# A change to a kernel

A Trainium2 kernel in raw Bass. Each change is traced through the code before it is run; then its result is given, and at the end why.

## The inputs

From the reference program:

~~~python
D_MODEL = 1024
BATCH = 1
SEQ = 256
DEPTH = 1
CHUNK = 64
Q_BLOCK = 128
MEM_LEN = 256
MEM_HEADS = 4
MEM_DIM = D_MODEL // MEM_HEADS
FOX_DIM = 64
FOX_W = D_MODEL // 4
FOX_HEADS = FOX_W // FOX_DIM
DIFF_QK_DIM = 32
DIFF_V_DIM = 2 * DIFF_QK_DIM
DIFF_W = D_MODEL // 4
DIFF_HEADS = DIFF_W // DIFF_V_DIM
HGRN_DIM = 128
HGRN_W = D_MODEL - FOX_W - DIFF_W
HGRN_HEADS = HGRN_W // HGRN_DIM
MIX_W = FOX_W + DIFF_W + HGRN_W
IN_SIZES = (FOX_W, FOX_W, FOX_W, FOX_HEADS, DIFF_W, DIFF_W, DIFF_W, HGRN_W, HGRN_W, HGRN_W, HGRN_W)
IN_W = sum(IN_SIZES)
N_EXPERTS = 16
N_GROUPS = 4
EXPERTS_PER_GROUP = N_EXPERTS // N_GROUPS
TOP_K = 2
EXPERT_FF = D_MODEL // 2
ALPHA = (2 * DEPTH) ** 0.25
BETA = (8 * DEPTH) ** -0.25
LN_EPS = 1e-5
DEPTH_2 = 2
HEAD_DIM = 64
N_SLOTS = D_MODEL // HEAD_DIM
A_HEADS = 8
A_LATENT = 128
IDX_HEADS = 8
IDX_DIM = 64
A_TOPK_MAX = 256
B_HEADS = 8
B_KV_HEADS = 2
B_WINDOW = 128
C_HEADS = 16
C_KV_HEADS = 2
CMP_BLOCK = 32
CMP_STRIDE = 16
SLC_BLOCK = 64
def setup_inputs(seed=0):
    out = dict(first_inputs(seed))
    for name, value in second_inputs(seed + 1).items():
        if name != "x":
            out[name + "_2"] = value
    return out
def setup_inputs(seed=0):
    import zlib
    import numpy as np
    out = dict(_drawn_inputs(seed))
    spreads = {}
    factors = {'lam_k2': 8.0,
     'diff_norm_g': 2.829,
     'hgrn_norm_g': 3.123,
     'ev_ckv_gain_2': 8.0,
     'ev_sinks_2': 64.0,
     'od_pe_k_2': 27.071,
     'od_pe_v_2': 4.287}
    for name, (base, spread) in spreads.items():
        noise = np.random.default_rng([zlib.crc32(name.encode()), seed]).standard_normal(out[name].shape)
        drawn = base * np.exp(spread * noise) if base else spread * noise
        out[name] = jnp.asarray(drawn.astype(out[name].dtype))
    for name, factor in factors.items():
        out[name] = (out[name] * factor).astype(out[name].dtype)
    return out
~~~

## The kernel

This version passes the check below. Parts that the changes do not touch are left out, as marked.

~~~python
import math
from contextlib import ExitStack
import numpy as np
import concourse.bass as bass
from concourse import mybir
ALU = mybir.AluOpType
ACT = mybir.ActivationFunctionType
AX = mybir.AxisListType
F32 = mybir.dt.float32
R32 = mybir.dt.float32r
P = 128
T = 256
TT = T // P
D = 1024
KT = D // P
COLS = 256
# ... lines 17 to 22 left out
EPS = 1e-5
# ... lines 24 to 33 left out
N_CMP = 15
# ... lines 35 to 38 left out
def shape_constants():
# ... lines 40 to 65 left out
    at, off = {}, 0
    for name, a in parts:
        at[name] = (off, a.shape[1])
# ... lines 69 to 82 left out
    rows = np.stack([onehot(dist, dist >= 0), onehot(dist, (dist >= 0) & (dist < 128)), onehot(fwd, fwd >= 0)], 1)
# ... lines 84 to 86 left out
class Layer:
# ... lines 88 to 116 left out
    def adds(self, r, u, k):
# ... lines 118 to 124 left out
class Tally:
    def __init__(self, eng, sem):
        self.eng, self.sem, self.n = eng, sem, 0
    def did(self, ins):
        ins.then_inc(self.sem, 1)
        self.n += 1
    def wait(self):
        self.eng.wait_ge(self.sem, self.n)
def two_block_kernel(nc, I, out):
    ctx = ExitStack()
    with ctx:
        def sb(name, shape):
            return ctx.enter_context(nc.sbuf_tensor(name, shape, F32))[tuple(slice(None) for _ in shape)]
# ... lines 138 to 142 left out
        def sem(name):
            return ctx.enter_context(nc.semaphore(name))
# ... lines 145 to 154 left out
        S, S_r = sb_rounded("S", [P, 3, TT, T])
# ... lines 156 to 210 left out
        halves_mem, halves_hT, halves_yT = (hT_r, Region(0, arena_r).get(KT, T)), (yT_r, memT_r), (hT_r, memT_r)
        xa_kv = [(kv[:, 0:1024].rearrange("p (j t) -> p j t", j=4), kv[:, 1024:2048].rearrange("p (t c) -> p t c", t=TT))
                 for kv in (mv[:].rearrange("p a b -> p (a b)"), mkT[:].rearrange("p a b -> p (a b)"))]
        acc_of = {"moe1": Region(2560).get(TT, D), "moe2": Region(9728).get(TT, D)}
# ... lines 215 to 273 left out
        stats, mvar, veps, std, rstd = tiny(TT, 4, 6), tiny(TT, 2), tiny(TT), tiny(TT), tiny(TT)
# ... lines 275 to 297 left out
        F = [ctx.enter_context(nc.psum_tensor(f"psF{i}", [P, 512], F32)) for i in range(4)]
        B = [ctx.enter_context(nc.psum_tensor(f"psB{i}", [P, 512], F32)) for i in range(4)]
        def pair(bank, w=T):
            return bank[:, 0:2 * w].rearrange("p (a b) -> p a b", a=2)
        x_in, mem_in, mem2_in = sem("x_in"), sem("mem_in"), sem("mem2_in")
        eye_in = sem("identity_in")
        weights_high, weights_low = sem("weights_high"), sem("weights_low")
        inputs_high, inputs_low = sem("inputs_high"), sem("inputs_low")
        consts_in, params_in, table_in = sem("consts_in"), sem("params_in"), sem("table_in")
        late_params_in = sem("late_params_in")
        gb_in = sem("gb_in")
        w_in = [sem(f"weights_in{i}") for i in range(RING)]
        out_stored = sem("out_stored")
        rows_out, rows_back = sem("bias_rows_out"), sem("bias_rows_back")
        set_up = sem("set_up")
        part_used = sem("compress_part_used")
# ... lines 314 to 319 stand in the diff
        dve_step, act_step, pool_step = sem("dve_step"), sem("act_step"), sem("pool_step")
        gu_ready, sg_ready, hid_ready = sem("gate_up_ready"), sem("silu_ready"), sem("hidden_ready")
        y_ready, y_added = sem("y_ready"), sem("y_added")
        to_act, from_act = sem("dve_to_act"), sem("act_to_dve")
        logf_ready = sem("log_forget_ready")
        squares_ready, y_normed = sem("squares_ready"), sem("y_normed")
        latents_ready, penalty_ready = sem("latents_ready"), sem("penalty_ready")
        dense_hi, dense_lo = sem("dense_high"), sem("dense_low")
        dense_hi_down, dense_lo_down = sem("dense_high_down"), sem("dense_low_down")
        tokens_hi, tokens_lo, hid_parted = sem("tokens_high"), sem("tokens_low"), sem("hidden_parted")
        tokens_ready, cmp_ready = sem("compressed_tokens_ready"), sem("compressed_probs_ready")
        idx_used = sem("indexer_product_used")
        hg_arg, hg_exp, hg_w = sem("level_argument"), sem("level_decay"), sem("level_operands")
        hg_scores, hg_masked, hg_pv = sem("level_scores"), sem("level_masked"), sem("level_pv")
        layers = {"moe1": Layer("moe1", ("w1", "w3", "w2"), 2, E1, FF1, False),
                  "moe2": Layer("moe2", ("moe_w_gate_2", "moe_w_up_2", "moe_w_down_2"), 1, E2, FF2, True)}
        for name, layer in layers.items():
            layer.q = {k: sem(f"{name}_{k}") for k in (
# ... lines 338 to 340 left out
            layer.q["w_in"] = [sem(f"{name}_weights_in{i}") for i in range(layer.ring)]
        chosen_ready, counted = sem("experts_chosen"), sem("experts_counted")
# ... lines 343 to 352 left out
        def chunk(src, kt=KT, w=COLS, split=False):
# ... lines 354 to 372 left out
        adds = []
        turned_by_halves = []
        def unit(stage, kind, args, dest, func=ACT.Copy, scale=1.0):
# ... lines 376 to 384 left out
        def add_span(stage):
            n = [i for i, u in enumerate(adds) if u[0] == stage]
            return n[0], n[-1] + 1
        bank_of = {}
        bank_free = {}
        def transposes(stage, src, dst, norm=None):
            u0 = len(units)
# ... lines 392 to 397 left out
        def project(stage, kind, x, src, dest, c0, n, func=ACT.Copy, scale=1.0, plain=0):
# ... lines 399 to 402 left out
        def residual(stage, src, kt=KT):
# ... lines 404 to 595 left out
        def diff_map(j, c):
            rows = slice(32 * (2 * (j % 2) + c), 32 * (2 * (j % 2) + c) + 32)
# ... lines 598 to 663 left out
        G, U, Y, Z = F[0], F[1], B[0:2], [F[2], F[3], B[2], B[3]]
# ... lines 665 to 685 left out
        def _(sp):
            sp.dma_start(mem_tok, I["mem"][0].rearrange("(t p) d -> p t d", p=P)).then_inc(mem_in, 16)
            sp.dma_start(eye, I["const_wide"][:, EYE]).then_inc(eye_in, 16)
            def load(c):
# ... lines 690 to 692 left out
                for row, n, at, src in pieces:
                    _, a, w = src.shape
# ... lines 695 to 794 left out
            for name in ("moe1", "dense", "moe2"):
# ... lines 796 to 798 left out
                if name == "dense":
                    _, steps, before = phases["dense"]
# ... lines 801 to 812 left out
        def _(pool):
# ... lines 814 to 854 left out
            pool.wait_ge(proj_saved, saved("mem1 values") - 1)
            load_gb(0)
            pool.wait_ge(proj_saved, saved("bias rows"))
# ... lines 858 to 879 left out
            pool.wait_ge(normed_half, 3 * 4)
# ... lines 881 to 884 left out
            pool.wait_ge(o_saved, groups_end("mix2"))
            hankel_rows(list(range(8, 16)), 0, hankel)
            load_gb(5)
            first, steps, _ = phases["dense"]
# ... lines 889 to 914 left out
        def _(pe):
            mm = nc.tensor.matmul
            def weights(c):
                pe.wait_ge(w_in[slot_of[c]], ready_at[c])
                _, kt, w = chunks[c]
# ... lines 920 to 923 left out
            def product(bank, x_hi_, x_lo_, w_hi_, w_lo_, start, stop, open_groups=False):
                x1, x2, w1, w2 = (v.bitcast(R32) for v in (x_hi_, x_lo_, w_hi_, w_lo_))
                mm(bank, x1, w1, start=start, stop=False, skip_group_check=open_groups)
                mm(bank, x1, w2, start=False, stop=False, skip_group_check=open_groups)
                return mm(bank, x2, w1, start=False, stop=stop, skip_group_check=open_groups)
# ... lines 929 to 935 left out
            def split_weights(c):
                pe.wait_ge(weights_low, split_no[c] + 1)
                _, kt, w = chunks[c]
                return (x[:, slot, 0:kt * w].rearrange("p (a n) -> p a n", a=kt)
                        for x, slot in ((ring_r, hi_slot[c]), (ring_r, slot_of[c])))
            def emit(u):
                stage, kind, args, dest, _, _ = units[u]
# ... lines 943 to 949 left out
                if kind == "T" and args[1] in split_no and u in behind_norm:
                    whi, wlo = split_weights(args[1])
                    for a in input_pairs[of][1]:
                        for j in range(2):
                            cols = slice(P * j, P * j + P)
# ... lines 955 to 959 left out
                elif kind == "T" and args[1] in split_no:
                    whi, wlo = split_weights(args[1])
                    for j in range(2):
                        cols = slice(P * j, P * j + P)
# ... lines 964 to 967 left out
                elif kind == "tok" and args[1] in split_no:
                    whi, wlo = split_weights(args[1])
                    for t in range(TT):
                        rows = slice(P * t, P * t + P)
# ... lines 972 to 975 left out
                elif kind == "T":
                    x, c, kt, w, _, _ = args
# ... lines 978 to 997 left out
                elif kind == "tr":
                    src, j0, _ = args
# ... lines 1000 to 1033 left out
                elif kind == "sumsq":
                    lhs, sq, _ = args
# ... lines 1036 to 1066 left out
                elif kind == "join":
                    rows = slice(64 * args[0], 64 * args[0] + 18)
# ... lines 1069 to 1087 left out
            def turn_normed(norm):
                u0 = turned_by_halves[norm][1]
                for t in range(TT):
                    pe.wait_ge(normed_half, 3 * norm + t + 1)
                    for u in range(u0, u0 + 4):
                        if t == 0 and u < u0 + 2:
                            pe.wait_ge(proj_saved, u - 1)
                        if t == 1 and u == u0 + 2:
                            pe.wait_ge(normed_half, 3 * norm + 3)
                        src, j0, _ = units[u][2]
# ... lines 1098 to 1102 left out
            def add(stage, early=0):
                a0, a1 = add_span(stage)
                ks = [2 * pair_ + b for pair_ in input_pairs[stage][1] for b in range(2)]
                def some(a, mine):
                    _, c, _, _ = adds[a]
# ... lines 1108 to 1120 stand in the diff
                        pe.wait_ge(res_added, a - 3)
                    if early and a == a0:
                        some(a, ks[:early])
                        some(a + 1, ks[:early])
                    some(a, ks[early:] if a < a0 + 2 else ks).then_inc(res_ready, 1)
# ... lines 1126 to 1155 left out
            def values(bundle):
                for m in bundle:
# ... lines 1158 to 1161 left out
                    if mp.get("compressed") is not None:
                        j = mp["compressed"]
                        rows = slice(32 * (j // 2 % 4), 32 * (j // 2 % 4) + N_CMP)
# ... lines 1165 to 1229 left out
            def expert_steps(name):
                first, steps, before = phases[name]
                def gate_up(i, par, more):
                    for f in range(2):
                        n = 2 * (before + par) + f
                        pe.wait_ge(hid_ready, i * 4 + (n + 1))
                        for part in range(2):
# ... lines 1237 to 1239 left out
                            for k in range(KT):
                                cols = slice(P * f, P * f + P)
# ... lines 1242 to 1246 left out
                def down(i, par):
# ... lines 1248 to 1251 left out
                    for j in range(4):
                        t, c = j // 2, j % 2
                        pe.wait_ge(y_added, i * 8 + (4 * s + j + 1))
                        for f in range(2):
                            n, rows, cols = (2 * s + f) % 4, slice(P * t, P * t + P), slice(512 * c, 512 * c + 512)
# ... lines 1257 to 1264 left out
            def routed_round(layer, r):
                q, per, units_, group = layer.q, layer.per, layer.units, layer.group
                steps_done, units_done = r * layer.n, r * units_
                def rows(g):
# ... lines 1269 to 1293 left out
                def down(u, s, n, where, next_rows=None):
# ... lines 1295 to 1297 left out
                    for j in range(2):
# ... lines 1299 to 1301 left out
                        for f in range(2):
                            ff, first_, last_ = 2 * j + f, s == 0 and j == 0 and f == 0, s == per - 1 and j == 1 and f == 1
                            for c in range(2):
                                cols = slice(512 * c, 512 * c + 512)
# ... lines 1306 to 1319 left out
                def gather(u, spare):
                    buf = u % 3 if per == 1 else 0
                    pe.wait_ge(q["picked"], units_done + u + 1)
                    if spare is not None:
                        pe.wait_ge(q["added"], spare)
                    for a in range(2):
                        cols = slice(512 * a, 512 * a + 512)
                        for t in range(TT):
                            for x in (h_hi, h_lo):
                                ins = mm(Z[2 + a][:, :], pick_r[:, buf, t, :].bitcast(R32), x[:, t, cols].bitcast(R32),
                                         start=(t == 0 and x is h_hi), stop=(t == TT - 1 and x is h_lo))
                        ins.then_inc(q["gathered"], 1)
                def turn_rows(u):
                    rows_ = xg_rows1 if per == 1 else xg_rows2
                    for a in range(2):
                        pe.wait_ge(q["rows_saved"], (units_done + u) * 2 + 2)
                        for k in range(4):
                            kk = 4 * a + k
                            cols = slice(kk, None, KT) if per == 1 else slice(P * kk, P * kk + P)
# ... lines 1339 to 1362 left out
                def step(u, s, begin, end):
# ... lines 1364 to 1372 left out
                    behind = u - 1 if s == 1 or per == 1 else None
                    scattered = per == 1 and (isinstance(u, int) and u >= 2) or per > 1 and s == 1 and not begin
                    if not begins:
                        if s == 2:
                            pe.wait_ge(q["added"], layer.adds(r, u, 0))
                        elif per == 1 and (u >= 2 or not (isinstance(r, int) and r == 0)):
                            pe.wait_ge(q["added"], layer.adds(r, u - 2, 0))
# ... lines 1380 to 1386 left out
                    if per == 1 and not begin or per > 1 and s == 1:
                        mine = u if per > 1 else u - 1
                        if scattered:
                            pe.wait_ge(q["added"], layer.adds(r, out_of, 1))
# ... lines 1391 to 1404 left out
                if per == 1:
                    pe.wait_ge(q["added"], layer.adds(r, units_ - 2, 0))
                turn(layer.n)
                if per == 1:
                    pe.wait_ge(q["turned_act"], steps_done + layer.n)
                    scatter(units_ - 2)
                    pe.wait_ge(q["added"], layer.adds(r, units_ - 2, 1))
                    marks(units_ - 1)
                down(units_ - 1, per - 1, layer.n, "last")
                if per == 1:
                    pe.wait_ge(q["added"], layer.adds(r, units_ - 1, 0))
                scatter(units_ - 1)
                pe.wait_ge(q["added"], layer.adds(r, units_, 0))
# ... lines 1418 to 1437 left out
            pe.wait_ge(proj_saved, saved("forget sums"))
# ... lines 1439 to 1459 left out
            pe.wait_ge(counted, 1)
# ... lines 1461 to 1463 left out
            pe.wait_ge(proj_saved, saved("mem2 transposed"))
            run("mem2 keys and values")
            for i in range(2):
                turn_normed(3 * i + 3)
                if i == 0:
# ... lines 1469 to 1472 left out
                    pe.wait_ge(proj_saved, saved("mix2"))
# ... lines 1474 to 1480 left out
                    pe.wait_ge(proj_saved, saved("latent keys"))
# ... lines 1482 to 1485 left out
                else:
# ... lines 1487 to 1499 left out
                    for t in range(TT):
                        a = add_span("compressed logits")[0] + t
                        pe.wait_ge(res_added, a - 3)
# ... lines 1503 to 1505 left out
                        last.then_inc(res_ready, 1)
# ... lines 1507 to 1523 left out
                if i == 1:
# ... lines 1525 to 1528 left out
                    pe.wait_ge(counted, 2)
# ... lines 1530 to 1533 left out
        def _(act):
            step = Tally(act, act_step)
            asked = [0]
            ap_ = nc.scalar.activation
            def request():
                asked[0] += 1
                act.wait_ge(to_act, asked[0])
            def answer(ins):
                ins.then_inc(from_act, 1)
# ... lines 1543 to 1548 stand in the diff
                    _, kt, w = chunks[c]
                    act.wait_ge(w_in[slot_of[c]], ready_at[c])
                    if hi_before[c] is not None:
                        act.wait_ge(*freed[hi_before[c]])
                    ap_(ring_r[:, hi_slot[c], 0:kt * w].bitcast(R32), ring[:, slot_of[c], 0:kt * w], ACT.Copy)\
                        .then_inc(weights_high, 1)
# ... lines 1555 to 1560 left out
            def feed_last(stage):
                weight_highs(adds[add_span(stage)[1] - 1][1])
            def save_one(u):
                save_unit(u)
                if chunk_done(u) is not None:
                    weight_highs(chunk_done(u))
            def save(stage, later=0):
                u0, u1 = span(stage)
                for u in range(u0, u1 - later):
                    save_one(u)
                for u in range(u1 - later, u1):
# ... lines 1572 to 1580 stand in the diff
                    bank = proj_bank(u)
                    act.wait_ge(proj_ready, u + 1)
                    if kind == "tr" and args[2] is not None:
                        for j in range(2):
                            col = slice(args[1] + j, args[1] + j + 1)
                            ins = ap_(dest[:, j, :], bank[:, T * j:T * j + T], ACT.Identity,
# ... lines 1587 to 1625 left out
                    elif kind == "kc":
                        for b in range(2):
                            rows = slice(64 * b, 64 * b + 64)
# ... lines 1629 to 1675 left out
            def expert_steps(name):
                first, steps, before = phases[name]
                def one(i, par, more):
                    dense_high(i, par, 2)
                    for f in range(2):
# ... lines 1681 to 1683 left out
                        ap_(sg[:, n % 2], F[n % 4][:, 0:T], ACT.Silu).then_inc(sg_ready, 1)
# ... lines 1685 to 1696 left out
            def part_tokens(layer, alpha):
                act.wait_ge(ln_done, 3 if layer.name == "moe1" else 9)
                ap_(acc_of[layer.name], h[:], ACT.Copy, scale=alpha).then_inc(layer.q["added"], CREDIT)
                ap_(h_hi.bitcast(R32), h[:], ACT.Copy).then_inc(layer.q["tokens_act"], 1)
            def routed_round(layer, r):
# ... lines 1702 to 1718 left out
                def rows(u):
# ... lines 1720 to 1723 left out
                def slots(u):
                    for a in range(2 if layer.split else 1):
                        act.wait_ge(q["slots_ready"], (units_done + u) * 2 + (a + 1))
                        src, cut = Z[2 + a][:, :].rearrange("p (k s) -> p k s", k=4), slice(4 * a, 4 * a + 4)
# ... lines 1728 to 1827 left out
            part_tokens(layers["moe1"], ALPHA1)
            save("compressed bias")
            save("count1")
            act.wait_ge(counted, 1)
            routed_layer(layers["moe1"])
            save("mem2 transposed")
            first_highs("mem2 keys and values")
            root()
            save("mem2 keys and values", later=2)
# ... lines 1837 to 1843 stand in the diff
                    save("mix2")
                    save("bias tiles ahead of the indexer")
                    request()
                    answer(ap_(cstd, css, ACT.Sqrt))
                    save("indexer")
                    save("bias tiles behind the indexer")
                    save("mix2b")
                    save("latent queries")
                    save("latent keys")
                    attend("mix2")
                    save("latent out")
                else:
# ... lines 1856 to 1864 left out
                    keys = span("mix3 keys")
                    save_one(keys[0])
                    request()
                    pc = Pc.rearrange("p r t j n -> p (r t j) n")[:, :, 0:N_CMP]
                    answer(ap_(pc, pc, ACT.Exp))
                    for u in range(keys[0] + 1, keys[1]):
                        save_one(u)
                    save("compressed probs")
                    attend("mix3")
                feed(f"out{i + 2}")
# ... lines 1875 to 1881 stand in the diff
                attend(f"xa{i}")
                feed(f"xa{i} out")
                if i == 0:
# ... lines 1885 to 1891 stand in the diff
                    request()
                    e = route[:, 16:32]
                    answer(ap_(e, e, ACT.Exp))
                    part_tokens(layers["moe2"], ALPHA2)
                    save("count2")
                    act.wait_ge(counted, 2)
# ... lines 1898 to 1904 left out
        def _(dve):
# ... lines 1906 to 1908 left out
            def ask(ins):
                ins.then_inc(to_act, 1)
                answered[0] += 1
            def answer():
                dve.wait_ge(from_act, answered[0])
            def do(ins):
                step.did(ins)
                step.wait()
            norms = [0]
            def sums(src, j):
                for t in range(TT):
                    ins = V.bn_stats(stats[:, t, j, :], src[:, t, COLS * j:COLS * j + COLS])
                return ins
            lows = [0]
            def weight_lows(x):
                for c in halves_after(lows[0], x):
                    _, kt, w = chunks[c]
                    dve.wait_ge(weights_high, split_no[c] + 1)
                    raw = ring[:, slot_of[c], 0:kt * w]
                    V.tensor_tensor(ring_r[:, slot_of[c], 0:kt * w].bitcast(R32), raw, ring_r[:, hi_slot[c], 0:kt * w],
                                    ALU.subtract).then_inc(weights_low, 1)
                    lows[0] += 1
            def first_lows(stage):
                weight_lows(units[span(stage)[0]][2][1] - 1)
            def lows_through(stage, later=0):
                for u in range(span(stage)[0], span(stage)[1] - later):
                    if chunk_done(u) is not None:
                        weight_lows(chunk_done(u))
            def last_low(stage):
                weight_lows(adds[add_span(stage)[1] - 1][1])
            def input_pair(stage, i, x, halves_):
                first, order = input_pairs[stage]
                cut = slice(2 * order[i], 2 * order[i] + 2)
                hi_, lo_ = halves_
                V.tensor_copy(hi_[:, cut].bitcast(R32), x[:, cut]).then_inc(inputs_high, 1)
                dve.wait_ge(inputs_high, first + i + 1)
                V.tensor_tensor(lo_[:, cut].bitcast(R32), x[:, cut], hi_[:, cut], ALU.subtract).then_inc(inputs_low, 1)
# ... lines 1946 to 1952 left out
            def last_norm():
                for t in range(TT):
                    for j in range(D // COLS):
                        ins = V.bn_stats(stats[:, t, j, :], acc_of["moe2"][:, t, COLS * j:COLS * j + COLS])
                    do(ins)
                    do(V.bn_aggr(mvar[:, t, :], stats[:, t].rearrange("p a b -> p (a b)")))
                    ask(V.tensor_scalar(veps[:, t:t + 1], mvar[:, t, 1:2], EPS, None, ALU.add))
                    dve.wait_ge(gb_in, 32 * (norms[0] + 1))
                    V.scalar_tensor_tensor(out=h[:, t], in0=acc_of["moe2"][:, t], scalar=mvar[:, t, 0:1], in1=gb[:, 0],
                                           op0=ALU.subtract, op1=ALU.mult)
                    answer()
# ... lines 1964 to 1986 stand in the diff
                    inputs_turned(stage, f"ln{n} transposed", hT, halves_hT)
                if behind is not None:
                    behind()
                dve.wait_ge(gb_in, 32 * (n + 1))
                dve.wait_ge(normed_half, 3 * n + 3)
                dve.wait_ge(proj_saved, saved(f"ln{n} transposed"))
                for t in range(TT):
                    ins = V.scalar_tensor_tensor(out=h[:, t], in0=h[:, t], scalar=alpha, in1=gb[:, 0], op0=ALU.mult,
                                                 op1=ALU.mult) if alpha else V.tensor_tensor(h[:, t], h[:, t], gb[:, 0], ALU.mult)
                do(ins)
                for t in range(TT):
                    ins = V.scalar_tensor_tensor(out=h[:, t], in0=gb[:, 1], scalar=alpha, in1=h[:, t], op0=ALU.mult,
# ... lines 1999 to 2018 stand in the diff
                    bank = pair(F[mp["at"] % 4])
                    dve.wait_ge(logits_ready, m + 1)
                    if "mask" not in mp:
                        V.tensor_reduce(nmx[:, n], bank, AX.X, ALU.max, negate=True).then_inc(max_ready, 1)
                        continue
# ... lines 2024 to 2101 left out
            def place(sel, gates, n_exp, n):
# ... lines 2103 to 2116 left out
                V.tensor_scalar(crowded[:, n - 1:n], top, layer.slots + 0.5, None, ALU.is_gt).then_inc(counted, 1)
                dve.wait_ge(counted, n)
# ... lines 2119 to 2160 left out
            def dense_tokens():
                for a in range(4):
                    cut = slice(2 * a, 2 * a + 2)
                    dve.wait_ge(proj_saved, span("ln5 transposed")[0] + a + 1)
                    V.tensor_copy(x_hi[:, cut].bitcast(R32), hT[:, cut]).then_inc(tokens_hi, 1)
# ... lines 2166 to 2169 left out
            def expert_steps(name):
# ... lines 2171 to 2184 left out
                def gather(i, par, half=None):
                    s = before + par
                    for j in range(4) if half is None else (2 * half, 2 * half + 1):
                        t, c = j // 2, j % 2
                        dve.wait_ge(y_ready, i * 8 + (4 * s + j + 1))
                        dve.wait_ge(y_added, i * 8 + (4 * s + j + 1))
                        hs = h[:, t, 512 * c:512 * c + 512]
                        V.scalar_tensor_tensor(out=hs, in0=B[j][:, :], scalar=1.0, in1=hs, op0=ALU.mult,
                                               op1=ALU.add).then_inc(y_added, 1)
                def gather_or_end(i, par):
                    if not (isinstance(i, int) and i == (steps - 1) // 2):
                        gather(i, par)
                per_step_pair(nc.vector.Fori, steps, hidden, gather_or_end)
                first_lows("mix3")
                s, i = before, (steps - 1) // 2
                def sums_of(t):
                    for c in range(2):
                        done = i * 8 + (4 * s + 2 * t + c + 1)
                        dve.wait_ge(y_added, done + CREDIT)
# ... lines 2204 to 2213 stand in the diff
            def routed_round(layer, r):
                q, per, units_, group = layer.q, layer.per, layer.units, layer.group
                steps_done, units_done = r * layer.n, r * units_
                iota = const("iota")
                def past(semaphore, value):
# ... lines 2219 to 2233 left out
                def turned(n):
                    dve.wait_ge(q["turned_act"], steps_done + n)
                    V.tensor_tensor(hiddenT_lo.bitcast(R32), Z[0][:, :].rearrange("p (f s) -> p f s", f=4), hiddenT_hi,
                                    ALU.subtract).then_inc(q["turned_dve"], 1)
                def slots(u):
                    if layer.split:
                        for a in range(2):
                            cut = slice(4 * a, 4 * a + 4)
                            dve.wait_ge(q["slots_act"], (units_done + u) * 2 + (a + 1))
                            V.tensor_tensor(xgT_lo[:, cut].bitcast(R32), Z[2 + a][:, :].rearrange("p (k s) -> p k s", k=4),
                                            xgT_hi[:, cut], ALU.subtract).then_inc(q["slots_dve"], 1)
# ... lines 2245 to 2255 left out
                def y_low(u):
                    for c in range(2):
                        dve.wait_ge(q["y_act"], (units_done + u) * 2 + (c + 1))
                        V.scalar_tensor_tensor(out=halves_y[layer.name][1][:, c].bitcast(R32), in0=Y[c][:, :], scalar=gate_slot[:, 0:1],
                                               in1=halves_y[layer.name][0][:, c], op0=ALU.mult, op1=ALU.subtract).then_inc(q["y_dve"], 1)
                def scattered(u):
                    for k, (t, c) in enumerate(((0, 0), (0, 1), (1, 0), (1, 1))):
                        dve.wait_ge(q["scattered"], (units_done + u) * 4 + (k + 1))
                        dve.wait_ge(q["added"], layer.adds(r, u, k - 3))
                        part = acc_of[layer.name][:, t, 512 * c:512 * c + 512]
                        V.tensor_tensor(part, part, Z[(1 + k) % 4][:, :], ALU.add).then_inc(q["added"], 1)
# ... lines 2267 to 2300 left out
                if not (isinstance(r, int) and r == 0):
                    V.tensor_scalar(route_slot, route_slot, -1.0 * layer.slots, None, ALU.add).then_inc(q["shifted"], 1)
# ... lines 2303 to 2323 left out
                dve.wait_ge(q["added"], layer.adds(r, units_, 0))
# ... lines 2325 to 2328 left out
            V.memset(eps, EPS).then_inc(y_added, CREDIT)
            inputs_turned("mem1 keys", "mem1 transposed", memT, halves_mem)
            first_lows("mem1 keys")
            lows_through("mem1 keys")
            def params():
                lows_through("mem1 values")
                dve.wait_ge(params_in, 16 * N_PARAMS)
                for a in range(2):
                    ins = V.tensor_tensor(lamp[:, a], lamv[:, 2 * a], lamv[:, 2 * a + 1], ALU.mult)
                do(ins)
                ask(V.tensor_reduce(lams, lamp, AX.X, ALU.add))
# ... lines 2340 to 2346 stand in the diff
                if chunk_done(u) is not None:
                    weight_lows(chunk_done(u))
                if u == forget:
                    dve.wait_ge(proj_saved, forget)
                    do(V.tensor_tensor(ffx, ffx, foxb.unsqueeze(1).broadcast_to([P, TT, FOX_H]), ALU.add))
                    ask(V.scalar_tensor_tensor(out=flat(ffa), in0=flat(ffx), scalar=-1.0, in1=flat(ffx), op0=ALU.mult,
                                               op1=ALU.max))
                    ask(V.scalar_tensor_tensor(out=flat(bcT), in0=flat(hfT), scalar=-1.0, in1=flat(hfT), op0=ALU.mult,
# ... lines 2355 to 2369 left out
            def level_argument(lv):
                b = LEVELS[lv]
                cut = lambda x: x.rearrange("p h t -> p (h t)").rearrange("p (n a b) -> p n a b", a=2, b=b)
# ... lines 2373 to 2377 left out
                V.tensor_tensor(dst[:, :, 1, :], src[:, :, 1, :], ref, ALU.subtract).then_inc(hg_arg, 1)
# ... lines 2379 to 2382 left out
            dve.wait_ge(proj_saved, saved("forget sums"))
            attend("mix1")
            dve.wait_ge(o_saved, groups_end("mix1"))
# ... lines 2386 to 2414 left out
            for a in range(2):
# ... lines 2416 to 2421 left out
                input_pair("out1", 2 + a, yT, halves_yT)
            add("out1", ALPHA1)
            layer_norm(stage="mem1 queries", behind=lambda: last_low("out1"))
            lows_through("mem1 queries")
            attend("mem1", "mem1 out", [0, 1, 2, 3])
            add("mem1 out", ALPHA1)
            layer_norm()
            route1()
# ... lines 2430 to 2436 stand in the diff
                if i == 0:
                    dve.wait_ge(proj_saved, saved("mix2"))
                    for t in range(TT):
                        do(V.tensor_tensor_reduce(out=work[:, t, 0:P], in0=ckv[:, t], in1=ckv[:, t], scale=1.0,
                                                  scalar=0.0, op0=ALU.mult, op1=ALU.add, accum_out=css[:, t:t + 1]))
                    ask(V.tensor_scalar(css, css, 1.0 / P, EPS, ALU.mult, ALU.add))
                    answer()
                    do(V.reciprocal(crstd, cstd))
# ... lines 2445 to 2474 left out
                else:
# ... lines 2476 to 2480 left out
                    for t in range(TT):
                        a = add_span("compressed logits")[0] + t
                        dve.wait_ge(res_ready, a + 1)
                        V.tensor_tensor(Pc[:, :, t, :, 0:N_CMP],
                                        F[a % 4][:, 0:256].rearrange("p (j r n) -> p r j n", r=2, n=16)[:, :, :, 0:N_CMP],
                                        bcmp[:, :, t, :, 0:N_CMP], ALU.add).then_inc(res_added, 1)
                    dve.wait_ge(res_added, add_span("compressed logits")[1])
# ... lines 2488 to 2533 left out
        self.tensor, self.at = tensor, at
# ... lines 2535 to 2538 left out
def kernel(**inputs):
# ... lines 2540 to 2545 left out
    for name, a in named.items():
        a = np.ascontiguousarray(a)
        arrays[f"in_{name}_dram"] = a
        args[name] = nc.dram_tensor(f"in_{name}_dram", a.shape, mybir.dt.from_np(a.dtype), kind="ExternalInput").ap()
# ... lines 2550 to 2553 left out
~~~

## The check

Each version is built for the chip and then run in the instruction-level simulator with its race detector on. The run must end, and the outputs must be finite and agree with the reference within bounds. A version can fail by a data race, a semaphore race, a deadlock, NaN or inf, wrong values, a read of memory that it has not written, or a refusal by the build. The simulator fills memory that was never written with NaN and refuses most reads of bytes that still belong to an earlier tile.

## Change 1, to the kernel above

~~~diff
--- before.py
+++ after.py
@@ -314,6 +314,7 @@
         ln_done, normed_half = sem("ln_done"), sem("normed_half_ready")
         proj_ready, proj_saved = sem("proj_ready"), sem("proj_saved")
         res_ready, res_added = sem("res_ready"), sem("res_added")
+        res_half = sem("res_first_half_ready")
         logits_ready, max_ready = sem("logits_ready"), sem("max_ready")
         exp_ready, probs_ready = sem("exp_ready"), sem("probs_ready")
         pt_ready, pt_saved, pv_done, o_saved = sem("pt_ready"), sem("pt_saved"), sem("pv_done"), sem("o_saved")
@@ -1108,13 +1109,18 @@
                     bank = F[a % 4]
                     whi, wlo = split_weights(c)
                     for t in range(TT):
-                        rows = slice(P * t, P * t + P)
+                        rows, at = slice(P * t, P * t + P), COLS * t
+                        if a == a1 - 1 and t == 1:
+                            pe.wait_ge(res_added, a1 - 3)
+                            bank, at = F[a1 % 4], 0
                         for k in mine:
                             pair_ready(stage, k)
                             both = bool(early) and a < a0 + 2
-                            last = product(bank[:, COLS * t:COLS * t + COLS], halves_yT[0][:, k, rows],
+                            last = product(bank[:, at:at + COLS], halves_yT[0][:, k, rows],
                                            halves_yT[1][:, k, rows], whi[:, k, :], wlo[:, k, :],
                                            k == ks[0] and not (both and t), k == ks[-1], both)
+                        if a == a1 - 1 and t == 0:
+                            last.then_inc(res_half, 1)
                     return last
                 for a in range(a0, a1):
                     if a >= 4:
@@ -1543,6 +1549,9 @@
             def root():
                 request()
                 answer(ap_(std, veps, ACT.Sqrt))
+            def half_root(t):
+                request()
+                answer(ap_(std[:, t:t + 1], veps[:, t:t + 1], ACT.Sqrt))
             highs = [0]
             def weight_highs(x):
                 for c in halves_after(highs[0], x):
@@ -1572,9 +1581,10 @@
                     save_unit(u)
             def root_between(stage):
                 u0, u1 = span(stage)
+                half_root(0)
                 for u in range(u0, u1):
-                    if u == u0 + 2:
-                        root()
+                    if u == u0 + 1:
+                        half_root(1)
                     save_one(u)
             def save_unit(u):
                     _, kind, args, dest, func, scale = units[u]
@@ -1837,7 +1847,8 @@
             for i in range(2):
                 if i == 1:
                     first_highs("mix3")
-                    root()
+                    half_root(0)
+                    half_root(1)
                 save(f"ln{3 * i + 3} transposed")
                 if i == 0:
                     weight_highs(last_chunk("mem2 keys and values"))
@@ -1875,7 +1886,8 @@
                 if i == 0:
                     root_between("bias tiles again")
                 else:
-                    root()
+                    half_root(0)
+                    half_root(1)
                 feed_last(f"out{i + 2}")
                 save(f"ln{3 * i + 4} transposed")
                 save(f"xa{i} queries")
@@ -1885,7 +1897,8 @@
                     dense_high(0, 0, 0)
                     root_between("last bias tiles")
                 else:
-                    root()
+                    half_root(0)
+                    half_root(1)
                 save(f"ln{3 * i + 5} transposed")
                 if i == 1:
                     save("router2")
@@ -1964,23 +1977,31 @@
                     do(V.reciprocal(rstd[:, t:t + 1], std[:, t:t + 1]))
                     V.scalar_tensor_tensor(out=h[:, t], in0=h[:, t], scalar=rstd[:, t:t + 1], in1=gb[:, 1],
                                            op0=ALU.mult, op1=ALU.add).then_inc(ln_done, 1)
-            def layer_norm(src=None, counted=True, ahead=None, stage=None, behind=None, alpha=None):
-                src = h if src is None else src
+            def scale_normed(src, t, cut):
+                V.tensor_scalar(h[:, t, cut], src[:, t, cut], mvar[:, t, 0:1], rstd[:, t:t + 1],
+                                ALU.subtract, ALU.mult).then_inc(normed_half, 1)
+            def norm_half(t):
+                do(V.bn_aggr(mvar[:, t, :], stats[:, t].rearrange("p a b -> p (a b)")))
+                ask(V.tensor_scalar(veps[:, t:t + 1], mvar[:, t, 1:2], EPS, None, ALU.add))
+                answer()
+                do(V.reciprocal(rstd[:, t:t + 1], std[:, t:t + 1]))
+                for cut in (slice(0, D),) if t == 0 else (slice(0, D // 2), slice(D // 2, D)):
+                    scale_normed(h, t, cut)
+            def layer_norm(src=None, ahead=None, stage=None, behind=None, alpha=None):
                 n = norms[0]
                 norms[0] += 1
-                if not counted:
+                if src is not None:
                     for j in range(D // COLS):
                         ins = sums(src, j)
                     do(ins)
-                for t in range(TT):
-                    ins = V.bn_aggr(mvar[:, t, :], stats[:, t].rearrange("p a b -> p (a b)"))
-                do(ins)
-                ask(V.tensor_scalar(veps, mvar[:, :, 1], EPS, None, ALU.add))
-                answer()
-                do(V.reciprocal(rstd, std))
-                for t, cut in ((0, slice(0, D)), (1, slice(0, D // 2)), (1, slice(D // 2, D))):
-                    V.tensor_scalar(h[:, t, cut], src[:, t, cut], mvar[:, t, 0:1], rstd[:, t:t + 1],
-                                    ALU.subtract, ALU.mult).then_inc(normed_half, 1)
+                    for t in range(TT):
+                        ins = V.bn_aggr(mvar[:, t, :], stats[:, t].rearrange("p a b -> p (a b)"))
+                    do(ins)
+                    ask(V.tensor_scalar(veps, mvar[:, :, 1], EPS, None, ALU.add))
+                    answer()
+                    do(V.reciprocal(rstd, std))
+                    for t, cut in ((0, slice(0, D)), (1, slice(0, D // 2)), (1, slice(D // 2, D))):
+                        scale_normed(src, t, cut)
                 if ahead is not None:
                     ahead()
                 if stage is not None:
@@ -1999,20 +2020,39 @@
                                                  op1=ALU.add) if alpha else V.tensor_tensor(h[:, t], h[:, t], gb[:, 1], ALU.add)
                 ins.then_inc(ln_done, 1)
                 dve.wait_ge(ln_done, n + 1)
+            halves_added = [0]
             def add(stage, alpha, ahead_of_last=None):
-                for a in range(*add_span(stage)):
+                a0, a1 = add_span(stage)
+                for a in range(a0, a1 - 1):
                     _, c, _, j = adds[a]
                     hs = h[:, :, COLS * j:COLS * j + COLS]
                     dve.wait_ge(res_ready, a + 1)
                     V.scalar_tensor_tensor(out=hs, in0=hs, scalar=alpha, in1=pair(F[a % 4]), op0=ALU.mult,
                                            op1=ALU.add).then_inc(res_added, 1)
                     dve.wait_ge(res_added, a + 1)
-                    ins = sums(h, j)
-                    if a + 1 < add_span(stage)[1]:
+                    sums(h, j)
+                    if a + 2 < a1:
                         weight_lows(c)
-                    if a + 2 == add_span(stage)[1] and ahead_of_last is not None:
-                        ahead_of_last()
-                do(ins)
+                if ahead_of_last is not None:
+                    ahead_of_last()
+                _, _, _, j = adds[a1 - 1]
+                cols = slice(COLS * j, COLS * j + COLS)
+                halves_added[0] += 1
+                for t in range(TT):
+                    if t == 0:
+                        dve.wait_ge(res_half, halves_added[0])
+                    else:
+                        dve.wait_ge(res_ready, a1)
+                    ins = V.scalar_tensor_tensor(out=h[:, t, cols], in0=h[:, t, cols], scalar=alpha,
+                                                 in1=F[(a1 - 1 + t) % 4][:, 0:COLS], op0=ALU.mult, op1=ALU.add)
+                    if t == 0:
+                        do(ins)
+                    else:
+                        ins.then_inc(res_added, 1)
+                        dve.wait_ge(res_added, a1)
+                    do(V.bn_stats(stats[:, t, j, :], h[:, t, cols]))
+                    norm_half(t)
+                weight_lows(adds[a1 - 2][1])
             def score_bundle(bundle):
                 for m in bundle:
                     mp, (buf, n) = maps[m], s_of(m)
@@ -2204,10 +2244,10 @@
                         for j in (2 * c, 2 * c + 1):
                             ins = V.bn_stats(stats[:, t, j, :], h[:, t, COLS * j:COLS * j + COLS])
                     return ins
-                gather(i, 0, 0)
-                sums_of(0)
-                gather(i, 0, 1)
-                do(sums_of(1))
+                for t in range(TT):
+                    gather(i, 0, t)
+                    do(sums_of(t))
+                    norm_half(t)
             def token_lows(layer):
                 dve.wait_ge(layer.q["tokens_act"], 1)
                 V.tensor_tensor(h_lo.bitcast(R32), h[:], h_hi, ALU.subtract).then_inc(layer.q["tokens_dve"], 1)
@@ -2340,7 +2380,7 @@
                 V.tensor_scalar(dng, dng, 1.0 - LAM_INIT, None, ALU.mult)
                 do(V.tensor_scalar(nsinks, sinks, -1.0, None, ALU.mult))
             dve.wait_ge(x_in, 16)
-            layer_norm(counted=False, ahead=params, stage="mix1")
+            layer_norm(h, ahead=params, stage="mix1")
             flat = lambda x: x.rearrange("p a b -> p (a b)")
             forget = span("mix1")[0] + 3
             for u in range(*span("mix1")):
@@ -2430,7 +2470,7 @@
             routed_layer(layers["moe1"])
             inputs_turned("mem2 keys and values", "mem2 transposed", memT, halves_mem)
             first_lows("mem2 keys and values")
-            layer_norm(acc_of["moe1"], counted=False, ahead=lambda: lows_through("mem2 keys and values", later=2), stage="mix2",
+            layer_norm(acc_of["moe1"], ahead=lambda: lows_through("mem2 keys and values", later=2), stage="mix2",
                        behind=lambda: weight_lows(last_chunk("mem2 keys and values")))
             lows_through("mix2")
             for i in range(2):
~~~

### Trace

1. Hunks in order.
   - New semaphore `res_half`.
   - PE `some`: in the last product of a stage, token half t=1 moves to `F[a1 % 4]` columns 0:256 after a wait on `res_added`; half t=0 increments `res_half`.
   - ACT: `half_root(t)` touches one column of `std` and `veps`. `root_between` asks for half 0 first and half 1 after one saved unit. Three plain `root()` calls become two halves each.
   - DVE: `norm_half(t)` does aggregation, square root, reciprocal and scaling for one half. `layer_norm` keeps the whole form only when `src` is given.
   - DVE `add`: the last group is split by half, and one `weight_lows` moves behind the norm.
   - The dense tail becomes gather, sums and norm per half. Two `layer_norm` calls lose `counted`.

2. Bank arithmetic. D=1024 and COLS=256 give four adds per stage. If out1 starts the list, the spans are out1 0-3, mem1 out 4-7, out2 8-11, xa0 out 12-15, compressed logits 16-17, out3 18-21, xa1 out 22-25. For out1 the last add is a=3: t=0 sits in F[3] and t=1 in F[0], after `pe.wait_ge(res_added, 1)`. Add 0 was the tenant of F[0], and its DVE read carries that increment. For out3, a=21: F[1] and then F[2], wait 19, and add 18 lived in F[2]. The new bank is free when written.

3. Is the start flag right in the new bank? For the last add `both` is false, so `start` is true at `k == ks[0]` for each t. F[a1%4] gets its own clear of the written bits, and `[P,256]` fp32 is 1 KiB of a 2 KiB bank. DVE reads t=0 in one bank while PE writes the other, so these two accesses cannot collide.

4. Handshake counts. PE raises `res_half` once per `add` stage, and DVE waits 1, 2, 3 and so on through `halves_added`. `res_added` is still raised once for the last add, by t=1, after a wait on `res_ready` a1. Compressed logits bypass `add` on both sides. The totals agree.

5. Can the moved `weight_lows(adds[a1 - 2][1])` starve the last product? `halves_after` is not printed. An early start runs `some(a)` and `some(a + 1)` before the first `res_ready`, so two split chunks can exist before any add is done. That is consistent with chunk a1-1 being covered by the call after a1-3. No hang is shown by the printed lines.

6. Square-root requests. DVE asks twice per counted norm. At i=1 for ln6, and for ln7 and ln8, ACT has two `half_root` calls; at i=0 `root_between` supplies both. The first norm and the moe1 norm pass `src` and ask once. The ACT lines for ln1 and ln2 are left out. In `root_between`, ACT saves one unit between halves; DVE's second ask needs `res_ready` from PE, which precedes the bias tiles. No cycle appears.

7. Operands of `norm_half`. `veps[:, t:t+1]` is written by DVE before `ask`, and `std[:, t:t+1]` by ACT before `answer`. `bn_stats` for the last j is followed by `do`, whose wait on an in-order Vector queue also covers the earlier stats. `normed_half` goes up once for t=0 and twice for t=1, so 3n+1 and 3n+3 keep their numeric meaning. Scaling h[:,0] does not touch h[:,1].

8. What else did 3n+1 guarantee? Formerly the whole `add`, or both gathers, preceded every `normed_half`, so 3n+1 told PE that all PSUM reads of the residual were over. Now 3n+1 comes from `norm_half(0)`, before t=1 is added. PE in `turn_normed` takes `pe.wait_ge(normed_half, 3 * norm + t + 1)` and for t=0 writes four units u0..u0+3. Each holds two T-wide transposes, one full bank, and all four stay open until t=1, so four banks are needed. For t=0 only u0 and u0+1 have a further printed wait, `proj_saved` u-1; that speaks of ACT saves, not of DVE residual reads.

9. Test on the dense tail. `gather(i, 0, 0)` reads B[0] and B[1]; `norm_half(0)` then raises `normed_half` to 19; `gather(i, 0, 1)` reads B[2] and B[3] afterwards. By the printed lines, PE goes into `turn_normed(6)` and may write all four transpose banks after 19; the end of PE's `expert_steps` is left out. If u0+2 or u0+3 lies in B[2] or B[3], no printed wait orders the write with the gather. The Trainium skill's PSUM page says TensorE and VectorE on one bank and quadrant at once collide, without arbitration.

10. Test with those two units in F instead. The unread t=1 half is in F[0] after out1, mem1 out, out2 and xa0 out, and in F[2] after out3 and xa1 out. The pair F[0], F[1] meets the first group, and F[2], F[3] meets the second. Only an uneven choice such as F[1] and F[3] avoids both. The assignments in `transposes` (`bank_of`, `bank_free`) and the lines inside `turn_normed` after `src, j0` are left out; a `bank_free` wait there could still order them.

11. The lifetime of F[a1%4] against the next add: add a1 waits only for `res_added` a1-3, already met. PE gets there only after later transposes and attention, which depend on `normed_half` 3n+3, issued after the t=1 read. That reuse is ordered.

12. Weighing. Counts, start flags and the new bank's entry close. The riskiest new overlap is the PE transpose of t=0 against the DVE read of the t=1 residual in PSUM, since 3n+1 no longer covers that read. The usual bank choices leave it open in at least one norm, and only unprinted waits could close it. The forecast leans to a data race, with a pass close behind.

Verdict before the run: it fails with a data race (chance of passing: 48 in 100).

### Result

The version passed the check. It also gave the right result on a Trainium2 chip.

## Why change 1 passed

A near version failed with a data race:

~~~text
PsumBankConflict: PSUM bank conflict (core 0): DVE READ(psF3) and the earlier PE WRITE(psF3) both use PSUM bank 3, partitions 0-31, and nothing orders them: the earlier instruction is PE instruction #1508 and engine DVE is only synchronized with PE instructions through #1489.
Prior Instruction I-3846 :  PE Matmult out=[dt.float32@psF3_set+256:[[512, 128], [1, 256]]] in=[dt.float32r@ring_rounded_set+9728:[[12288, 128], [1, 256]], dt.float32r@hT_rounded_set+1664:[[2048, 128], [1, 128]]] start_tensor_calc=False stop_tensor_calc=False tile_size=(128, 128) tile_position=(0, 0) 
[cut]
~~~

From that version to this one:

~~~diff
--- before.py
+++ after.py
@@ -1110,9 +1110,12 @@
                     whi, wlo = split_weights(c)
                     for t in range(TT):
-                        rows = slice(P * t, P * t + P)
+                        rows, at = slice(P * t, P * t + P), COLS * t
+                        if a == a1 - 1 and t == 1:
+                            pe.wait_ge(res_added, a1 - 3)
+                            bank, at = F[a1 % 4], 0
                         for k in mine:
                             pair_ready(stage, k)
                             both = bool(early) and a < a0 + 2
-                            last = product(bank[:, COLS * t:COLS * t + COLS], halves_yT[0][:, k, rows],
+                            last = product(bank[:, at:at + COLS], halves_yT[0][:, k, rows],
                                            halves_yT[1][:, k, rows], whi[:, k, :], wlo[:, k, :],
                                            k == ks[0] and not (both and t), k == ks[-1], both)
@@ -2042,5 +2045,5 @@
                         dve.wait_ge(res_ready, a1)
                     ins = V.scalar_tensor_tensor(out=h[:, t, cols], in0=h[:, t, cols], scalar=alpha,
-                                                 in1=F[(a1 - 1) % 4][:, COLS * t:COLS * t + COLS], op0=ALU.mult, op1=ALU.add)
+                                                 in1=F[(a1 - 1 + t) % 4][:, 0:COLS], op0=ALU.mult, op1=ALU.add)
                     if t == 0:
                         do(ins)
~~~

The likeliest break is that DVE now reads token half 0 of a stage's last residual product while PE is still computing half 1. If `out1` starts the list `adds`, its last add is `a == 3`: half 0 is in `F[3]` columns 0:256, and `bank, at = F[a1 % 4], 0` puts half 1 in `F[0]`. DVE matches it with `F[(a1 - 1 + t) % 4][:, 0:COLS]`. `pe.wait_ge(res_added, a1 - 3)`, here 1, holds PE until add 0 has read `F[0]`.

The near version kept both halves in `F[(a1 - 1) % 4]`. Its message names a PE write at `psF3_set+256`, which is half 1's column offset, and an operand at `hT_rounded_set+1664` = 6·256 + 128, so k = 6, t = 1. `halves_yT[0]` is `hT_r`. The DVE read of psF3 is likely the half 0 add, released by `res_half`; the message prints no DVE instruction.

The deciding rule is in the Trainium skill's PSUM page: two engines may not access one bank and quadrant at once, even in disjoint columns. The message enforces it by bank and partitions. This version passed on the chip as well; the near version on a chip is not run.

The trace in hindsight. Steps 9 and 10 built a case on banks that are not printed, and step 12 wrongly made it the verdict. Step 10 says "Only an uneven choice such as F[1] and F[3] avoids both", and step 12 speaks of "usual bank choices", but no printed line gives units u0+2 and u0+3 a bank that DVE is still reading. Step 9's conclusion begins with "If": a conditional was weighed as a finding.

Step 8 rightly saw that `3 * norm + 1` now precedes the half 1 residual read. That weaker signal alone proves no shared bank. The run found no conflict there; which banks or waits separate them is not printed.

Steps 2 and 3 had already reached the real risk and closed it: a separate bank, its `res_added` wait, and its own start flag. Step 12 should have named that as the riskiest new access, since the printed PE and DVE lines settle it with `F[a1 % 4]` on both sides.

To carry over. When one PSUM product is split so that VectorE reads the first half while TensorE writes the second, check that the halves lie in different banks, that the second bank's previous reader is waited for, and that both engines compute the same bank index.
